# A change to a kernel

A Trainium2 kernel in raw Bass. Each change is traced through the code before it is run; then its result is given, and at the end why.

## The inputs

From the reference program:

~~~python
D_MODEL = 1024
BATCH = 1
SEQ = 256
DEPTH = 2
N_A_LAYERS = DEPTH // 2
N_B_LAYERS = DEPTH - N_A_LAYERS
PLE_DIM = 256
D_FF = 2816
EPS = 1e-6
N_SUBNORMS = 8
MLSTM_HEADS = 4
MLSTM_DV = D_MODEL // MLSTM_HEADS
MLSTM_DK = MLSTM_DV // 2
MLSTM_CHUNK = 128
MLSTM_QK_W = MLSTM_HEADS * MLSTM_DK
MLSTM_IN = 2 * MLSTM_QK_W + 2 * D_MODEL + 2 * MLSTM_HEADS
DIFF_HEAD_DIM = 64
DIFF_HEADS = D_MODEL // (2 * DIFF_HEAD_DIM)
Q_BLOCK = 128
DEPTH_2 = 1
N_HEADS = 16
HEAD_DIM = 64
ATTN_WIDTH = N_HEADS * HEAD_DIM
MOBA_BLOCK = 256
MOBA_TOPK = 3
MOBA_QBLOCK = 32
SSD_EXPAND = 2
SSD_INNER = SSD_EXPAND * D_MODEL
SSD_HEAD_DIM = 64
SSD_HEADS = SSD_INNER // SSD_HEAD_DIM
SSD_GROUPS = 8
SSD_STATE = 128
SSD_CONV = 4
SSD_CHUNK = 256
SSD_GN = SSD_GROUPS * SSD_STATE
SSD_CONV_CH = SSD_INNER + 2 * SSD_GN
PEER_HEADS = 8
PEER_NKEYS = 128
PEER_EXPERTS = PEER_NKEYS * PEER_NKEYS
PEER_QDIM = 256
PEER_TOPK = 16
PEER_TBLOCK = 128
N_BRANCH = 2
DEPTH_3 = 1
CHUNK = 64
D_RNN = 1280
def setup_inputs(seed=0):
    out = dict(first_inputs(seed))
    for name, value in second_inputs(seed + 1).items():
        if name != "x":
            out[name + "_2"] = value
    for name, value in third_inputs(seed + 2).items():
        if name != "x":
            out[name + "_3"] = value
    return out
def setup_inputs(seed=0):
    import zlib
    import numpy as np
    out = dict(_drawn_inputs(seed))
    spreads = {}
    factors = {'norm1_g_2': 6.719,
     'q_norm_g_2': 8.0,
     'k_norm_g_2': 8.0,
     'conv_b_2': 7.612,
     'd_skip_2': 28.792,
     'ssd_norm_g_2': 8.0,
     'norm2_g_2': 8.0,
     'w_peer_q_2': 3.027,
     'peer_keys1_2': 3.084,
     'peer_keys2_2': 3.102,
     'peer_u_2': 3.336,
     'peer_v_2': 3.048,
     'mix_norm_post_3': 16.594,
     'conv_a_b_3': 4.171,
     'b_rg_a_3': 64.0,
     'b_rg_x_3': 64.0,
     'b_merge_3': 64.0,
     'ffn_norm_post_3': 17.246,
     'conv_f_b_3': 26.649,
     'mix_norm_pre_3': 3.971,
     'ffn_norm_pre_3': 3.968}
    for name, (base, spread) in spreads.items():
        noise = np.random.default_rng([zlib.crc32(name.encode()), seed]).standard_normal(out[name].shape)
        drawn = base * np.exp(spread * noise) if base else spread * noise
        out[name] = jnp.asarray(drawn.astype(out[name].dtype))
    for name, factor in factors.items():
        out[name] = (out[name] * factor).astype(out[name].dtype)
    return out
~~~

## The kernel

This version passes the check below. Parts that the changes do not touch are left out, as marked.

~~~python
import math
from contextlib import ExitStack
import numpy as np
import concourse.bass as bass
from concourse import mybir
F32 = mybir.dt.float32
F32R = mybir.dt.float32r
BF16 = mybir.dt.bfloat16
U32 = mybir.dt.uint32
ALU = mybir.AluOpType
ACT = mybir.ActivationFunctionType
AX = mybir.AxisListType
# ... lines 13 to 17 left out
SELECTED = 72
# ... lines 19 to 38 left out
    def __init__(self, sem, at, known, step=1):
        self.sem, self.at, self.known, self.step, self.n, self.fresh = sem, at, known, step, 0, set()
    def mark(self, name=None):
        self.n += self.step
        if name is not None:
            if name in self.fresh:
                raise ValueError(f"{self.sem.name}: {name} twice")
            self.fresh.add(name)
            self.at[name] = self.n
        return self.sem, self.step
    def need(self, name):
        return self.sem, self.at[name] if self.known else self.at.get(name, 0)
    def last(self):
        return self.sem, self.n
class Banks:
    def __init__(self, ids, emptied):
        self.ids, self.emptied, self.n, self.turn, self.where = ids, emptied, 0, {}, {}
# ... lines 56 to 61 left out
        self.turn[b] = self.turn.get(b, 0) + 1
        self.where[name] = b, self.turn[b]
        return b
    def of(self, name):
        return self.where[name][0]
    def done(self, name):
        return self.emptied[self.where[name][0]], 1
    def gone(self, name):
        b, turn = self.where[name]
        return self.emptied[b], turn
# ... lines 72 to 74 left out
    def wait_ge(self, sem, value):
        if value > self.seen.get(sem.name, 0):
            self.h.wait_ge(sem, value)
            self.seen[sem.name] = value
# ... lines 79 to 81 left out
        for _ in range(self.steps):
# ... lines 83 to 85 left out
        for _ in range(n):
# ... lines 87 to 100 left out
    for _ in range(wait):
# ... lines 102 to 109 left out
    for _ in range(n):
# ... lines 111 to 114 left out
def bc(ap, shape):
    return ap.broadcast_to(shape)
def weight_chunks(d):
# ... lines 118 to 142 left out
    def gated(w, nf, width):
# ... lines 144 to 215 left out
def groups_of(n):
    def until(m):
        return min(max(m - FIRST_HOT, 0) * 64 // (LAST_HOT - FIRST_HOT), 64)
    return range(until(n), until(n + 1))
def hot_at(n):
# ... lines 221 to 226 stand in the diff
    "vec", "var", "row_sum", "xn_part", "x_sum", "x_var", "xn_low", "x_turned", "hid", "ffn_lo", "out_lo",
    "prob", "part", "chan",
    "act", "square", "x_square", "xn_high", "turn_hi", "hid_hi", "out_hi", "expd", "gated", "beside",
    "pow", "pool",
# ... lines 231 to 234 left out
class Program:
    def __init__(self, nc, d, out, mem, ctx, marks, known):
# ... lines 237 to 242 left out
        self.dma = {n: Signal(sem("dma_" + n), marks.setdefault(n, {}), known, 16) for n in DMAS}
# ... lines 244 to 248 left out
        self.aux = Banks([4, 5, 6, 7], emptied)
        self.left, self.right = Banks([1, 2], emptied), Banks([3, 0], emptied)
        self.late = Banks([3, 0, 1, 2], emptied)
        self.left.turn = self.right.turn = self.late.turn = self.main.turn
        self.full, self.row_read = {}, {}
        self.chunks, self.chunk_at = weight_chunks(d)
        self.pieces = [(c, i) for c, (_, _, ps) in enumerate(self.chunks) for i in range(len(ps))]
        self.last_piece = np.cumsum([len(ps) for _, _, ps in self.chunks]).tolist()
# ... lines 257 to 288 left out
        done = made = -1
        for n in range(len(self.pieces)):
# ... lines 291 to 294 left out
                done += 1
            made = min(done, n + AHEAD if made < 0 else made + (2 if n in down_of or made < n + AHEAD else 1))
# ... lines 297 to 304 stand in the diff
        for c in range(len(self.chunks)):
            free = [r for r in range(NRAW) if r < 2 or not u + SELECTED // 2 <= c < u + 66]
# ... lines 307 to 317 left out
    def ar(self, off, *shape):
        n = int(np.prod(shape))
        v = self.AR[:, off:off + n]
        if len(shape) == 2:
            v = v.rearrange("p (a b) -> p a b", b=shape[1])
        if len(shape) == 3:
            v = v.rearrange("p (a b c) -> p a b c", b=shape[1], c=shape[2])
        return v
# ... lines 326 to 329 left out
        o, _, p = COL[name]
# ... lines 331 to 343 left out
    def next_four(self, key):
        return self.first_after[key] + (9 if key in ("f01", "f11") else 3)
# ... lines 346 to 372 left out
    def decays(self, g):
        return self.ar(8192 + g % 4 * 1536, 4, 384)
    def gb(self, slot):
        return self.AR[:, 28672 + slot * 1024:28672 + (slot + 1) * 1024]
ROW_LOADS = ["f00", "ml", "f01", "p0", "f10", "df", "f11", "p1", "misc", "m3", "f3"]
# ... lines 378 to 391 left out
def tensor_engine(k):
    nc, ps, X, d = k.nc, k.ps, k.X, k.d
    mm, transpose = nc.tensor.matmul, nc.tensor.transpose
    pe, main, aux, s = On(nc.tensor), k.main, k.aux, k.s
    ident, identb, wide_banks = k.ident, k.identb, k.wide_banks
    mkq, mqk = (bc(k.mask[:, o:o + 128].unsqueeze(1), [128, 2, 128]) for o in (0, 128))
    def weights():
        n = pe.cur
        pe.cur += 1
        pe.go_on()
        pe.wait_ge(k.hi_made, n + 1)
        _, hi, lo = k.piece(n)
        return n, hi, lo
# ... lines 405 to 407 left out
        k.full[name] = s["mm"].last()
    def turn_half(key, prev, j, banks=aux, per=4):
# ... lines 410 to 422 left out
    def turned_x(key, banks=(aux, aux), per=4):
        def of(c, j=None, high=False):
            c0 = c - c % per
            if high:
                return [s["turn_hi"].need((key, j, c))]
            return [banks[i].gone((key, i, c0)) if c % per == per - 1 else s["x_turned"].need((key, i, c))
                    for i in ((0, 1) if j is None else (j,))]
        return of
    def turn(key, src, each, n=8, banks=main):
        for c0 in range(0, n, 8):
            cs = range(c0, c0 + 8, 2)
            banks = aux if c0 else banks
            for c in cs:
                b = banks.take(pe, (key, c))
                for j in range(2):
                    pe.wait_ge(*each(c, j))
                    for cc in range(2):
                        ins = transpose(ps[:, b, cc * 256 + j * 128:cc * 256 + j * 128 + 128],
                                        src[:, j, (c + cc) * 128:(c + cc + 1) * 128], ident[:])
                filled((key, c), ins)
    def turned(key, banks=main):
        def of(c):
            if c % 2 == 0:
                return [s["x_turned"].need((key, c))]
            return [(banks if c < 8 else aux).gone((key, c - c % 2))]
# ... lines 448 to 483 left out
    def turn_back(key, n, names, banks=main):
# ... lines 485 to 582 left out
    def small(key, n, M, ready):
        m, hi, lo = weights()
        b = main.take(pe, (key, "small"))
        for g in range(n):
            gs = slice(g * M, g * M + M)
# ... lines 588 to 603 left out
        k.full[key] = k.piece_read, n + 1
# ... lines 605 to 625 left out
    def gated(key, nf, ready, second=None, third=nothing):
# ... lines 627 to 653 left out
        for _ in range(n):
# ... lines 655 to 675 left out
    def mlstm(prev):
# ... lines 677 to 682 left out
        def decays():
            for _ in range(6):
                yield
            b = aux.take(pe, ("ml", "cols"))
            pe.wait_ge(*s["vec"].need("ml.rows"))
            for i, r in enumerate((a_, m_)):
                for j in range(2):
                    ins = transpose(ps[:, b, i * 256 + j * 128:i * 256 + j * 128 + 128],
                                    r[:, j * 128:(j + 1) * 128], ident[:])
            filled(("ml", "cols"), ins)
            yield
            for h in range(5):
                if h < 4:
                    b = aux.take(pe, ("ml", "w", h))
                    sel = bc(ident[:, h:h + 1], [128, 128])
                    mm(ps[:, b, 0:256], sel, nA, start=True, stop=False)
                    mm(ps[:, b, 256:384], sel, nA[:, 128:256], start=False, stop=False)
                    ins = mm(k.diagonal(b), identb[:], mkq, start=False, stop=True)
                    filled(("ml", "w", h), ins)
                    yield
                if h:
                    n = h - 1
                    b = aux.take(pe, ("ml", "p", n))
                    pe.wait_ge(*main.gone(("ml.k", 2)))
                    mm(ps[:, b, 0:256], kT[:, n, 0:128], qT[:, n, :], start=True, stop=True)
                    ins = mm(ps[:, b, 256:384], kT[:, n, 128:256], qT[:, n, 128:256],
                             start=True, stop=True)
                    filled(("ml", "p", n), ins)
                    yield
# ... lines 712 to 779 left out
    def turn_prob(name, D, need, banks=aux):
# ... lines 781 to 876 left out
    def mix2(prev):
# ... lines 878 to 884 left out
        def turn_qk():
            for _ in range(6):
                yield
            for i, z in enumerate((qt, kt)):
                for c in range(0, 8, 2):
                    b = aux.take(pe, ("m2.qk", i, c))
                    pe.wait_ge(*s["part"].need(("m2.qk", i)))
# ... lines 892 to 898 left out
        def score(h):
            q = k.half_q("m2", 6144, h // 2, h % 2)
            b = aux.take(pe, ("m2", "s", h))
            for i, c in ((0, 6), (1, 2), (1, 6)):
                pe.wait_ge(*aux.gone(("m2.qk", i, c)))
            mm(ps[:, b, 0:128], q[:, 0:128], kT[:, h // 2, 0:128], start=True, stop=True)
            ins = mm(ps[:, b, 128:384], q[:, 128:256], kT[:, h // 2, :], start=True, stop=True)
            filled(("m2", "s", h), ins)
        def attention():
            yield from turn_qk()
            yield from attend("m2", score, vv, qt, E_, dT, main.gone(("m2.v", 512, 1)),
# ... lines 910 to 912 left out
        tokens("m2.ga", 1024, X, rx)
        pe.finish()
# ... lines 915 to 932 stand in the diff
            b = aux.take(pe, ("m2.xs", f))
            pe.wait_ge(*s["act"].need(("m2.conv", f)))
            for q in range(2):
                for j in range(2):
                    ins = transpose(ps[:, b, j * 256 + q * 128:j * 256 + q * 128 + 128],
                                    m[:, q, j * 128:(j + 1) * 128], ident[:])
            filled(("m2.xs", f), ins)
# ... lines 940 to 947 left out
            if 4 <= f < 20:
                turn_x(f - 4)
# ... lines 950 to 971 stand in the diff
                    group(n)
                if n >= 2:
                    sums(n - 2)
            done = until
            if k0 == 0:
                bs = [k.left.take(pe, ("m2.gb", s0, j)) for j in range(2)]
            n, hi, lo = weights()
            rows_mm(bs, n, hi, lo, X, k0, 2, 512, k0 == 0, k0 == 6, rx).then_inc(k.piece_read, 1)
# ... lines 980 to 986 stand in the diff
                b = k.late.take(pe, ("m2.o", c))
                for j in range(2):
                    pe.wait_ge(*s["part"].need(("m2.o", s0, j)))
                    for cc in range(2):
                        ins = transpose(ps[:, b, cc * 256 + j * 128:cc * 256 + j * 128 + 128],
                                        mix[:, j, (c + cc) * 128:(c + cc + 1) * 128], ident[:])
# ... lines 993 to 1005 left out
    def peer(prev):
# ... lines 1007 to 1029 left out
        def selected():
            b0, b1 = aux.take(pe, ("pr", "sel", 0)), aux.take(pe, ("pr", "sel", 1))
            pe.wait_ge(*s["vec"].need("pr.sel"))
# ... lines 1033 to 1037 left out
        def weigh(g):
            b = aux.take(pe, ("pr.w", g))
            pe.wait_ge(*s["prob"].need(("pr.hot", g)))
# ... lines 1041 to 1060 left out
    def mix3(prev):
# ... lines 1062 to 1085 left out
        def score(h):
            q = k.half_q("m3", 17536, h // 2, h % 2)
            b = aux.take(pe, ("m3", "s", h))
            sel, less = k.sel[0:96, h:h + 1], k.sel[0:96, 32 + h:33 + h]
            pe.wait_ge(*main.gone(("m3.k", 6)))
            pe.wait_ge(*s["vec"].need("m3.cx"))
            mm(ps[:, b, 0:384], bc(less, [96, 128]), cx, start=True, stop=False)
            for o, n, q0 in ((0, 128, 0), (128, 256, 128)):
                mm(ps[:, b, o:o + n], cx[:, 128 + q0:256 + q0], bc(sel, [96, n]), start=False, stop=False)
                mm(ps[:, b, o:o + n], q[:, q0:q0 + 128], kT[:, h // 2, 0:n], start=False, stop=False)
            ins = mm(k.diagonal(b), identb[:], mqk, start=False, stop=True)
            filled(("m3", "s", h), ins)
# ... lines 1098 to 1143 left out
def sync_engine(k):
    nc, d, dma, s = k.nc, k.d, k.dma, k.s
    sp = On(nc.sync)
    load = nc.sync.dma_start
# ... lines 1148 to 1151 left out
    rows = {k.chunk_at["misc" if key == "misc" else "down " + key]: key for key in ROW_LOADS}
    for c, (shape, src, _) in enumerate(k.chunks):
# ... lines 1154 to 1179 left out
def gpsimd_engine(k):
    nc, d, dma, s = k.nc, k.d, k.dma, k.s
    gp = On(nc.gpsimd)
    load = nc.gpsimd.dma_start
    st, half = k.st, k.half
    def inverse_root(dst, src, need, name):
        gp.wait_ge(*need)
        nc.gpsimd.tensor_tensor(dst, src, half[:, 0:src.shape[1]], ALU.pow).then_inc(*s["pow"].mark(name))
    def lower(n):
        src, hi, lo = k.piece(n)
        gp.wait_ge(k.hi_made, n + 1)
        nc.gpsimd.tensor_tensor(lo, src, hi.bitcast(F32), ALU.subtract).then_inc(k.lo_pool, 1)
# ... lines 1192 to 1204 left out
    def normed(prev):
        for j in range(2):
            gp.wait_ge(*s["xn_low"].need((prev, j)))
            gp.wait_ge(*s["xn_high"].need((prev, j)))
# ... lines 1209 to 1212 left out
    cc = k.ar(18432, 64)
# ... lines 1214 to 1218 left out
    load(k.ar(13312, 2, 256), d["pT"][0]).then_inc(*dma["pin"].mark(0))
# ... lines 1220 to 1231 left out
    load(k.ar(13312, 2, 256), d["pT"][1]).then_inc(*dma["pin"].mark(1))
# ... lines 1233 to 1235 left out
    load(k.ar(10240, 384), d["kpack"][:, 512:896]).then_inc(*dma["dist_in"].mark("dist"))
    sm = k.ar(10624, 128)
    for i in range(2):
# ... lines 1239 to 1286 stand in the diff
    B0 = 88 * 256
    for j in range(2):
        load(k.ar(B0 - 2048 + 1024 * j, 8, 128), d["keys"][j]).then_inc(*dma["keys_in"].mark(j + 1))
    for n in range(1, SELECTED, 2):
        lower(k.u_first + n)
    OA, OB = k.hot()
    ih1, ih2, gw = k.xsel[:, 0:256], k.xsel[:, 256:512], k.xsel[:, 512:768]
    gp.wait_ge(*k.aux.gone(("pr", "sel", 1)))
    for need in k.chunk_halved(k.hot_after):
        gp.wait_ge(*need)
    for g in range(64):
        if g >= 2:
            gp.wait_ge(*k.full["pr.w", g - 2])
# ... lines 1300 to 1304 left out
    gp.wait_ge(*k.full["pr", "k", 111])
    gp.wait_ge(*dma["spilled"].need("x"))
    load(k.x, k.spill).then_inc(*dma["refilled"].mark("x"))
    residual("pr", False, True)
    normed("pr")
    for i in range(2):
        load(k.ar((17536, 20864)[i], 26, 128), d["rg"][i]).then_inc(*dma["rg_in"].mark(i))
    gp.wait_ge(*k.full["m3.ga", 2])
# ... lines 1313 to 1317 left out
def vector_engine(k):
    nc, ps, X, st, x, XN, d = k.nc, k.ps, k.X, k.st, k.x, k.XN, k.d
    v, main, aux, s, full = On(nc.vector), k.main, k.aux, k.s, k.full
    te = nc.vector
    step = s["vec"]
    v.made = 0
    col, half = k.col, k.half
    def low_to(m):
        while v.made <= min(m, len(k.pieces) - 1):
            if v.made not in k.on_pool:
                src, hi, lo = k.piece(v.made)
                v.wait_ge(k.hi_made, v.made + 1)
                te.tensor_tensor(lo, src, hi.bitcast(F32), ALU.subtract).then_inc(k.lo_made, 1)
            v.made += 1
    def weights():
        low_to(k.upto[v.cur] - 1)
        v.cur += 1
        v.go_on()
    def chained(ins, name=None):
        sem, by = step.mark(name)
        ins.then_inc(sem, by)
        v.wait_ge(*step.last())
# ... lines 1340 to 1351 left out
    def turned_x(key, dst, g, banks=(aux, aux), per=4):
        hi, lo = dst
        def of(j, tiles=range(8)):
            ts = slice(j * 128, (j + 1) * 128)
            for c in tiles:
                c0 = c - c % per
                b = banks[j].of((key, j, c0))
                v.wait_ge(*s["turn_hi"].need((key, j, c0 + per - 1)))
                te.scalar_tensor_tensor(lo[:, c, ts], ps[:, b, (c - c0) * 128:(c - c0) * 128 + 128], g(c),
                                        hi[:, c, ts].bitcast(F32), ALU.mult, ALU.subtract) \
                    .then_inc(*(banks[j].done((key, j, c0)) if c == c0 + per - 1 else s["x_turned"].mark((key, j, c))))
        return of
    def residual(key, src, banks, row, factor, more, arrive, pre=nothing):
# ... lines 1365 to 1599 left out
    def mlstm(prev):
        vx = k.ar(4096, 2, 4, 257)
        row = [k.AR[0:4, 6400 + 256 * i:6656 + 256 * i] for i in range(9)]
        li, lf, e, r0, r1, ones, F_, a_, A_ = row
        m_, nA = e, r0
        ym, wT, Pt = k.ar(9216, 2, 1024), k.ar(11264, 4, 384), k.ar(12800, 4, 384)
        cc = k.ar(18432, 64)
# ... lines 1607 to 1619 left out
        def decays():
            yield from gates()
            for _ in range(4):
                yield
            b = aux.of(("ml", "cols"))
            v.wait_ge(*full["ml", "cols"])
            te.tensor_copy(cc[:, 0:16].rearrange("p (r h) -> p r h", h=4),
                           ps[:, b, :].rearrange("p (r c) -> p r c", c=128)[:, :, 0:4]) \
                .then_inc(*aux.done(("ml", "cols")))
            yield
            for h in range(5):
                if h < 4:
                    yield
                if h:
                    n = h - 1
                    v.wait_ge(*full["ml", "p", n])
                    v.wait_ge(*aux.gone(("ml", "w", n)))
                    te.tensor_tensor(Pt[:, n, :], ps[:, aux.of(("ml", "p", n)), 0:384], wT[:, n, :], ALU.mult) \
                        .then_inc(*aux.done(("ml", "p", n)))
                    yield
# ... lines 1640 to 1664 left out
        for _ in range(4):
# ... lines 1666 to 1734 left out
    def prob_low(key, dT, banks=aux):
# ... lines 1736 to 1869 left out
    def mix2(prev):
# ... lines 1871 to 1886 left out
        def qk_norm():
# ... lines 1888 to 1901 left out
            for i, z in enumerate((qt, kt)):
# ... lines 1903 to 1905 left out
                for j in range(2):
# ... lines 1907 to 1911 left out
                    if j:
                        ins.then_inc(*s["part"].mark(("m2.qk", i)))
# ... lines 1914 to 1920 left out
                te.tensor_scalar(k.odd_heads("m2", c), two(b), col("qn", 1), None, ALU.mult)
# ... lines 1922 to 1936 left out
        def score(h):
            b = aux.of(("m2", "s", h))
            sl = Sb[:, h % 2, :]
            v.wait_ge(*full["m2", "s", h])
            v.wait_ge(*k.dma["dist_in"].need("dist"))
            if h >= 2:
                v.wait_ge(*s["expd"].need(("m2", h - 2)))
            te.scalar_tensor_tensor(sl, dist, -2.0 ** (-8.0 * (h + 1) / 16), ps[:, b, 0:384], ALU.mult, ALU.add) \
                .then_inc(*aux.done(("m2", "s", h)))
            negative_max(32 + 12 * (h % 3), lambda j: sl[:, 0:128] if j == 0 else sl[:, 128:384],
                         aux.gone(("m2", "s", h))).then_inc(*s["row_sum"].mark(("m2", h)))
# ... lines 1948 to 1955 left out
        gA, mix, zz = k.ar(23552, 2, 1024), k.ar(17408, 2, 1024), k.ar(19456, 2, 2048)
        def attn_out(c, j):
            v.wait_ge(*full["m2.ya", c, j])
            v.wait_ge(*s["gated"].need("m2.ga"))
# ... lines 1960 to 1962 left out
        xs, tmpc = k.ar(4096, 2, 2048), k.ar(15360, 6, 256)
        rw = [k.AR[0:96, 23552 + 256 * i:23808 + 256 * i] for i in range(6)]
        dt, e_, r0, r1, ones, ac = rw
        cc, cbs = k.ar(25088, 256), k.ar(25344, 2, 384)
# ... lines 1967 to 1969 left out
        te.tensor_scalar(dt, ps[0:96, main.of(("m2", "small")), 0:256], col("dtb"), None, ALU.add) \
            .then_inc(*main.done(("m2", "small")))
        def dt_rows():
            v.wait_ge(*s["act"].need("m2.e"))
            yield
# ... lines 1975 to 1980 stand in the diff
            chained(te.tensor_scalar(e_, dt, cc[0:96, 255:256], None, ALU.mult))
            yield
# ... lines 1983 to 1993 stand in the diff
            weights()
            m = tmpc[:, f // 2 % 3 * 2:f // 2 % 3 * 2 + 2, :]
            b = main.of(("m2.c", f))
            v.wait_ge(*s["turn_hi"].need(("m2.c", f)))
            for tap in (1, 2, 3):
                for q in range(2):
                    if tap > 1:
                        v.wait_ge(*step.need(("m2.c", f, tap - 1, q)))
# ... lines 2002 to 2004 left out
                    if tap < 3:
                        ins.then_inc(*step.mark(("m2.c", f, tap, q)))
            ins.then_inc(*main.done(("m2.c", f)))
# ... lines 2008 to 2025 stand in the diff
            for q in range(4):
                h = 4 * g + q
                hs = slice(h * 64, h * 64 + 64)
                ins = te.scalar_tensor_tensor(xs[:, :, hs], xs[:, :, hs], gv[:, 256 + h:257 + h],
                                              y[:, :, q * 64:q * 64 + 64], ALU.mult, ALU.add)
# ... lines 2031 to 2036 stand in the diff
            for j in range(2):
                n = 144 + 2 * g + j
                te.tensor_scalar(xs[:, j, gs], xs[:, j, gs], cc[:, n:n + 1], None, ALU.mult) \
                    .then_inc(*s["chan"].mark(("m2", g, j)))
        def moment(g):
            n = 2 * g
            v.wait_ge(*s["square"].need(("m2.y", g)))
# ... lines 2044 to 2065 stand in the diff
        gB, tt, mx = k.ar(15360, 2, 1024), k.ar(2048, 2, 512), k.pair(4096, 8)
        def ssd_out(c):
            for j in range(2):
                v.wait_ge(*full["m2.ys", c, j])
                v.wait_ge(*s["gated"].need("m2.gb"))
                te.tensor_tensor(tt[:, j, :], ps[:, k.late.of(("m2.ys", c, j)), :], gB[:, j, c:c + 512], ALU.mult) \
                    .then_inc(*k.late.done(("m2.ys", c, j)))
            for j in range(2):
                v.wait_ge(*k.late.gone(("m2.ys", c, j)))
                te.tensor_tensor(mix[:, j, c:c + 512], mix[:, j, c:c + 512], tt[:, j, :], ALU.add) \
                    .then_inc(*s["part"].mark(("m2.o", c, j)))
        def mixed(c):
            for f in (c // 128, c // 128 + 2):
                v.wait_ge(*s["out_hi"].need(("m2.o", f)))
                te.tensor_tensor(mx[1][:, f:f + 2, :], two(k.late.of(("m2.o", f))), mx[0][:, f:f + 2, :].bitcast(F32),
                                 ALU.subtract).then_inc(*k.late.done(("m2.o", f)))
# ... lines 2082 to 2089 left out
    def peer(prev):
# ... lines 2091 to 2094 left out
        for _ in range(4):
# ... lines 2096 to 2185 left out
        OA, _ = k.hot()
# ... lines 2187 to 2231 left out
        def part(t):
# ... lines 2233 to 2239 left out
    def mix3(prev):
# ... lines 2241 to 2244 left out
        for i, _ in enumerate(log1p(lm[0], lm[1], lm[2])):
# ... lines 2246 to 2250 left out
        def conv(f0):
# ... lines 2252 to 2262 left out
        for _ in range(4):
# ... lines 2264 to 2267 left out
        rw = [k.AR[0:96, 25216 + 256 * i:25472 + 256 * i] for i in range(4)]
        cum, e_, cumr, ones = rw
# ... lines 2270 to 2272 left out
        te.tensor_scalar(cum, ps[0:96, main.of(("m3", "small")), 0:256], col("fo"), None, ALU.add) \
# ... lines 2274 to 2331 left out
        for _ in cum_rows():
# ... lines 2333 to 2341 left out
        def score(h):
            b = aux.of(("m3", "s", h))
            negative_max(32 + 12 * (h % 3), lambda j: ps[:, b, 0:128] if j == 0 else ps[:, b, 128:384],
                         full["m3", "s", h]).then_inc(*s["row_sum"].mark(("m3", h)))
# ... lines 2346 to 2443 left out
    def scaled(j, h):
        hs = slice(h * 512, (h + 1) * 512)
        te.tensor_scalar(XN[:, j, hs], x[:, j, hs], st[:, 28 + j:29 + j], None, ALU.mult) \
            .then_inc(*s["xn_part"].mark(("in", j, h)))
# ... lines 2448 to 2499 left out
def scalar_engine(k):
    nc, ps, X, st, x, XN, d = k.nc, k.ps, k.X, k.st, k.x, k.XN, k.d
    a, main, aux, s, full = On(nc.scalar), k.main, k.aux, k.s, k.full
# ... lines 2503 to 2515 left out
    def weights():
        high_to(k.upto[a.cur])
        a.cur += 1
        a.go_on()
# ... lines 2520 to 2527 left out
    def turned_x(key, dst, g, banks=(aux, aux), per=4):
        def of(j, parts=range(0, 8, per)):
            ts = slice(j * 128, (j + 1) * 128)
            for c0 in parts:
                b = banks[j].of((key, j, c0))
                a.wait_ge(*full[key, j, c0])
                for c in range(c0, c0 + per):
                    act(dst[0][:, c, ts], ps[:, b, (c - c0) * 128:(c - c0) * 128 + 128], ACT.Copy, scale=g(c)) \
                        .then_inc(*s["turn_hi"].mark((key, j, c)))
        return of
    def residual(key, src, banks, row, factor, more, arrive, pre=nothing, mid=nothing):
# ... lines 2539 to 2719 left out
        act(dst, dst, ACT.Exp, scale=-1.0).then_inc(*s["act"].mark(name))
    def mlstm(prev):
# ... lines 2722 to 2725 left out
        cc = k.ar(18432, 64)
# ... lines 2727 to 2730 left out
        def decays():
            for _ in range(6):
                yield
            a.wait_ge(*aux.gone(("ml", "cols")))
            act(cc[:, 16:24], cc[:, 8:16], ACT.Exp, scale=-1.0).then_inc(*s["act"].mark("ml.em"))
            yield
            for h in range(5):
                if h < 4:
                    b = aux.of(("ml", "w", h))
                    a.wait_ge(*full["ml", "w", h])
                    act(wT[:, h, 0:256], ps[:, b, 0:256], ACT.Exp, bias=cc[:, h:h + 1])
                    act(wT[:, h, 256:384], ps[:, b, 256:384], ACT.Exp, bias=cc[:, 4 + h:5 + h]) \
                        .then_inc(*aux.done(("ml", "w", h)))
                    yield
                if h:
                    yield
# ... lines 2747 to 2756 left out
        for _ in range(4):
# ... lines 2758 to 2885 left out
    def attend(key, src, E_, yT, release):
# ... lines 2887 to 2894 left out
        def out_tiles(c):
            a.wait_ge(*full[key, "y", c])
            act(yT[0][:, c:c + 2, :], two(aux.of((key, "y", c))), ACT.Copy).then_inc(*s["out_hi"].mark((key, c)))
# ... lines 2898 to 2901 left out
    def mix2(prev):
        qt, kt, vv = k.ar(0, 2, 1024), k.ar(2048, 2, 1024), k.ar(4096, 2, 1024)
        Sb, E_, kT = k.ar(10752, 2, 384), k.ar(11520, 2, 384), k.ar(8192, 8, 256)
        zz, gA = k.ar(19456, 2, 2048), k.ar(23552, 2, 1024)
        tokens(lambda c, j: None, 1024)
        def qk_norm():
            for i, z in enumerate((qt, kt)):
                for j in range(2):
                    a.wait_ge(*main.gone(("m2." + "qk"[i], 512, j)))
                    a.wait_ge(*main.gone(("m2." + "qk"[i], 0, j)))
                    if i:
                        a.wait_ge(*s["vec"].need(("m2.red", 0, j)))
# ... lines 2914 to 2938 left out
        act(k.ar(23552, 2048), k.ar(23552, 2048), ACT.Sigmoid).then_inc(*s["gated"].mark("m2.ga"))
        a.wait_ge(*main.gone(("m2.z", 1536, 1)))
        for j in range(2):
            features(nothing, "m2.ya", 2)
            ins = act(zz[:, j, :], zz[:, j, :], ACT.Silu)
        ins.then_inc(*s["gated"].mark("m2.z"))
# ... lines 2945 to 2952 stand in the diff
            exp_neg_abs(e_, dt, "m2.e")
# ... lines 2954 to 2959 stand in the diff
            dst = m if f < 16 else (BT if f < 24 else CT)[:, f % 8:f % 8 + 2, :]
            a.wait_ge(*main.gone(("m2.c", f)))
            act(dst, m, ACT.Silu).then_inc(*s["act"].mark(("m2.conv", f)))
        def rows_x(f):
            a.wait_ge(*full["m2.xs", f])
            act(xs[:, :, f * 128:(f + 2) * 128], ps[:, aux.of(("m2.xs", f)), :].rearrange("p (j c) -> p j c", c=256),
                ACT.Copy).then_inc(*aux.done(("m2.xs", f)))
        a.begin(dt_rows(), 1)
        for f in range(0, 32, 2):
# ... lines 2969 to 2972 left out
            if f >= 6:
                a.wait_ge(*(full["m2.xs", f - 6] if f < 22 else s["act"].need(("m2.conv", f - 6))))
# ... lines 2975 to 2982 left out
        a.finish()
        silu(30)
# ... lines 2985 to 3015 stand in the diff
                    a.wait_ge(*full["m2.gb", c, j])
                    act(gB[:, j, c:c + 512], ps[:, k.left.of(("m2.gb", c, j)), :], ACT.Copy) \
                        .then_inc(*k.left.done(("m2.gb", c, j)))
        ssm(10)
        turned("m2.n", k.pair(8192, 16, lo=19456), lambda c: col("sn", c), n=16, banks=k.late)
        a.wait_ge(*k.left.gone(("m2.gb", 512, 1)))
        act(k.ar(15360, 2048), k.ar(15360, 2048), ACT.Sigmoid).then_inc(*s["gated"].mark("m2.gb"))
        def mixed(c):
            for f in (c // 128, c // 128 + 2):
                a.wait_ge(*full["m2.o", f])
                act(mx[0][:, f:f + 2, :], two(k.late.of(("m2.o", f))), ACT.Copy).then_inc(*s["out_hi"].mark(("m2.o", f)))
# ... lines 3027 to 3031 left out
    def peer(prev):
# ... lines 3033 to 3035 left out
        for _ in range(4):
            weights()
        split("pr.q")
        for f in range(4, 16):
# ... lines 3040 to 3044 left out
            act(qT[:, f, :], ps[:, main.of(("pr.q", f)), 256:512], ACT.Copy).then_inc(*s["beside"].mark(("pr.q", f)))
# ... lines 3046 to 3052 left out
        _, OB = k.hot()
# ... lines 3054 to 3092 left out
        def part(t):
# ... lines 3094 to 3105 left out
    def mix3(prev):
# ... lines 3107 to 3110 left out
        def conv(f0):
# ... lines 3112 to 3117 left out
        for _ in range(4):
# ... lines 3119 to 3128 left out
        rw = [k.AR[0:96, 25216 + 256 * i:25472 + 256 * i] for i in range(2)]
        cum, e_ = rw
# ... lines 3131 to 3133 left out
        for f in range(0, 10, 2):
            for i in range(2):
                b = main.of(("m3.rg", f, i))
                a.wait_ge(*full["m3.rg", f, i])
                for g in range(2):
                    ins = act((rr, ii)[i][:, f + g, :], ps[:, b, g * 256:g * 256 + 256], ACT.Sigmoid,
                              bias=col(("ra", "rx")[i], f + g))
# ... lines 3141 to 3313 left out
def memory(nc, ctx):
# ... lines 3315 to 3319 left out
    AR = sb("AR", [128, 32768])
# ... lines 3321 to 3333 left out
    return (raw, halves, AR, part_at, XX[:], XF, sb("cols", [128, NCOL]),
            sb("ident", [128, 128]), sb("identb", [128, 128], BF16), sb("sel", [128, 48], F32R), sb("iota", [128, 128]),
# ... lines 3336 to 3342 stand in the diff
def in_half(a):
    z = np.zeros_like(a)
    return np.concatenate([np.concatenate([a, z]), np.concatenate([z, a])], 1)
def constants():
    i = np.arange(128)
    ident = np.eye(128, dtype=np.float32)
# ... lines 3349 to 3371 left out
        "cb": tiles(z["conv_b_2"]), "mp": tiles(z["mix_norm_pre_3"]), "fp": tiles(z["ffn_norm_pre_3"]),
# ... lines 3373 to 3399 left out
    full = np.zeros((2, 1280, 1280), np.float32)
# ... lines 3401 to 3415 left out
~~~

## The check

Each version is built for the chip and then run in the instruction-level simulator with its race detector on. The run must end, and the outputs must be finite and agree with the reference within bounds. A version can fail by a data race, a semaphore race, a deadlock, NaN or inf, wrong values, a read of memory that it has not written, or a refusal by the build. The simulator fills memory that was never written with NaN and refuses most reads of bytes that still belong to an earlier tile. The race detector takes semaphore waits and drains, with what follows from them, as order. Queue order serves between TensorE's matmuls and transposes, except in the row-tile case below; on another engine it does not order a compute instruction's write after an earlier compute instruction's read, whatever the distance. It also counts as data races, when nothing orders them, two engines on one PSUM bank and 32-partition quadrant, reads included; two matmuls from different row tiles of one tiling mode into one bank and quadrant; and two Pool instructions in which different Q7 cores both read or both write the same 16 partitions, the cores being counted from each operand's start partition. A wait on an engine's compute instruction covers its earlier compute instructions. Most reads of SBUF or PSUM bytes last written under another tensor's name are refused, padding included.

## Change 1, to the kernel above

~~~diff
--- before.py
+++ after.py
@@ -221,6 +221,8 @@
     return (0,) if n == FIRST_HOT - 1 else [g for g in groups_of(n) if g]
 def weighed_before(f):
     return groups_of(f).stop
+SSM_STEPS = (0, 1, 2, 4, 5, 7, 8, 10)
+POOL_SCALED = 6
 BAND = [(o, i) for o in range(10) for i in range(10)
         if 128 * i < 80 * ((128 * o + 127) // 80 + 1) and 128 * i + 128 > 80 * (128 * o // 80)]
 SIGNALS = [
@@ -297,8 +299,7 @@
             self.upto.append(made)
         u = self.chunk_at["pr.u"]
         self.u_first = self.last_piece[u - 1]
-        self.misc_first = self.last_piece[self.chunk_at["misc"] - 1]
-        self.on_pool = [0] + [self.misc_first + n for n in range(1, 8, 2)] + [self.u_first + n for n in range(1, SELECTED, 2)] + [self.next_four("m3") - 1]
+        self.on_pool = [0] + [self.u_first + n for n in range(1, SELECTED, 2)] + [self.next_four("m3") - 1]
         self.slot, self.loads, self.before = [], [], []
         used = {r: None for r in range(NRAW)}
         count = {r: 0 for r in range(NRAW)}
@@ -915,18 +916,15 @@
         tokens("m2.ya", 1024, k.pair(13312, 8), lambda c: [aux.gone(("m2", "y", c - c % 2))])
         BT, CT = k.ar(0, 8, 256), k.ar(2048, 8, 256)
         xs, tmpc = k.ar(4096, 2, 2048), k.ar(15360, 6, 256)
-        rw = [k.AR[0:32, 23552 + 256 * i:23808 + 256 * i] for i in range(6)]
-        dt, ac = rw[0], rw[5]
+        shift = k.AR[0:32, 24320:24576]
         small("m2", 1, 96, rx)
         def dt_cols():
-            for _ in range(13):
+            for _ in range(16):
                 yield
             b = aux.take(pe, ("m2", "cols"))
-            pe.wait_ge(*s["vec"].need("m2.rows"))
-            for i, r in enumerate((dt, ac)):
-                for j in range(2):
-                    ins = transpose(ps[:, b, i * 64 + j * 32:i * 64 + j * 32 + 32],
-                                    r[:, j * 128:(j + 1) * 128], ident[0:32, 0:32])
+            pe.wait_ge(*s["vec"].need("m2.shift"))
+            for j in range(2):
+                ins = transpose(ps[:, b, j * 32:j * 32 + 32], shift[:, j * 128:(j + 1) * 128], ident[0:32, 0:32])
             filled(("m2", "cols"), ins)
         def turn_x(f):
             m = tmpc[:, f // 2 % 3 * 2:f // 2 % 3 * 2 + 2, :]
@@ -950,22 +948,22 @@
         pe.finish()
         def group(g):
             b = k.right.take(pe, ("m2", "cb", g))
-            pe.wait_ge(*s["act"].need(("m2.conv", 30)))
+            pe.wait_ge(*s["act"].need(("m2.conv", 24 + g - g % 2)))
             mm(ps[:, b, 0:256], BT[:, g, 0:128], CT[:, g, :], start=True, stop=True)
             ins = mm(ps[:, b, 256:384], BT[:, g, 128:256], CT[:, g, 128:256], start=True, stop=True)
             filled(("m2", "cb", g), ins)
         def sums(g):
             b = aux.take(pe, ("m2", "ssm", g))
+            pe.wait_ge(*s["prob"].need(("m2.L", g)))
             for h in range(4 * g, 4 * g + 4):
                 o, L = h % 4 * 64, k.decays(g)[:, h % 4, :]
                 hs = slice(h * 64, h * 64 + 64)
-                pe.wait_ge(*s["prob"].need(("m2.L", h)))
                 mm(ps[:, b, o:o + 64], L[:, 0:128], xs[:, 0, hs], start=True, stop=True)
                 mm(ps[:, b, 256 + o:320 + o], L[:, 128:256], xs[:, 0, hs], start=True, stop=False)
                 ins = mm(ps[:, b, 256 + o:320 + o], L[:, 256:384], xs[:, 1, hs], start=False, stop=True)
             filled(("m2", "ssm", g), ins)
         done = 0
-        for i, until in enumerate((2, 2, 3, 4, 6, 8, 10, 10)):
+        for i, until in enumerate(SSM_STEPS):
             s0, k0 = i // 4 * 512, i % 4 * 2
             for n in range(done, until):
                 if n < 8:
@@ -980,7 +978,8 @@
             if k0 == 6:
                 for j in range(2):
                     k.full["m2.gb", s0, j] = k.piece_read, n + 1
-        turn("m2.n", xs, lambda c, j: s["chan"].need(("m2", c // 2, j)), n=16, banks=k.late)
+        turn("m2.n", xs, lambda c, j: (s["pool"] if c // 2 < POOL_SCALED else s["chan"]).need(("m2", c // 2, j)),
+             n=16, banks=k.late)
         mix = k.ar(17408, 2, 1024)
         def turn_mix(s0):
             for c in (s0 // 128, s0 // 128 + 2):
@@ -1239,48 +1238,43 @@
         for j in range(2):
             o = 32 * i + 16 * j
             inverse_root(sm[:, 64 + o:80 + o], sm[:, o:o + 16], s["var"].need(("m2.qk", i)), ("m2.qk", i, j))
-    cc, xs, zz = k.ar(25088, 256), k.ar(4096, 2, 2048), k.ar(19456, 2, 2048)
+    cc, xs, ac = k.ar(25088, 256), k.ar(4096, 2, 2048), k.AR[0:32, 24832:25088]
     gp.wait_ge(*s["vec"].need("m2.rows"))
-    load(k.rows, k.AR[0:32, 24832:25088]).then_inc(*dma["rows_out"].mark("m2"))
+    load(k.rows[:, 0:256], ac).then_inc(*dma["rows_out"].mark())
+    load(k.rows[:, 256:384], ac[:, 128:256]).then_inc(*dma["rows_out"].mark("m2"))
     def spread(g):
-        rows, L = k.rows[4 * g:4 * g + 4, :], k.decays(g)
         if g == 0:
             gp.wait_ge(*dma["rows_out"].need("m2"))
         if g >= 4:
             gp.wait_ge(*k.full["m2", "ssm", g - 4])
-        load(L[:, :, 0:256], rows.partition_broadcast(128)).then_inc(*dma[f"decay_in{g % 4}"].mark())
-        load(L[:, :, 256:384], rows[:, 128:256].partition_broadcast(128)).then_inc(*dma[f"decay_in{g % 4}"].mark(g))
+        load(k.decays(g), k.rows[4 * g:4 * g + 4, :].partition_broadcast(128)).then_inc(*dma[f"decay_in{g % 4}"].mark(g))
     def masked(g):
         gp.wait_ge(*dma[f"decay_in{g % 4}"].need(g))
         for o in (0, 256):
             L = k.decays(g)[:, :, o:o + 128]
             ins = nc.gpsimd.affine_select(L, L, [[0, 4], [1, 128]], ALU.is_ge, NEG, base=0, channel_multiplier=-1)
         ins.then_inc(*s["pool"].mark(("m2.L", g)))
-    def scaled_by_z(g):
+    def scaled(g):
         gs = slice(g * 256, g * 256 + 256)
-        gp.wait_ge(*s["gated"].need("m2.z"))
-        gp.wait_ge(*k.aux.gone(("m2", "ssm", g)))
-        nc.gpsimd.tensor_tensor(xs[:, :, gs], xs[:, :, gs], zz[:, :, gs], ALU.mult).then_inc(*s["pool"].mark(("m2.y", g)))
-    def root(g):
-        n = 2 * g
-        inverse_root(cc[:, 144 + n:146 + n], cc[:, 128 + n:130 + n], s["var"].need(("m2.g", g)), ("m2.g", g))
+        gp.wait_ge(*s["pow"].need(("m2.g", g)))
+        for j in range(2):
+            n = 144 + 2 * g + j
+            nc.gpsimd.tensor_scalar(xs[:, j, gs], xs[:, j, gs], cc[:, n:n + 1], None, ALU.mult) \
+                .then_inc(*s["pool"].mark(("m2", g, j)))
     for g in range(4):
         spread(g)
     for g in range(4):
         masked(g)
-    lower(k.misc_first + 1)
-    lower(k.misc_first + 3)
-    for g in range(8):
+    for g in range(9):
         if g < 4:
             spread(g + 4)
-        scaled_by_z(g)
-        if g >= 1:
-            root(g - 1)
+        if g:
+            n = 2 * g - 2
+            inverse_root(cc[:, 144 + n:146 + n], cc[:, 128 + n:130 + n], s["var"].need(("m2.g", g - 1)), ("m2.g", g - 1))
+        if 1 <= g <= POOL_SCALED:
+            scaled(g - 1)
         if g < 4:
             masked(g + 4)
-        if g in (0, 2):
-            lower(k.misc_first + 5 + g)
-    root(7)
     residual("m2", False, True)
     normed("m2")
     load(k.spill, k.x).then_inc(*dma["spilled"].mark("x"))
@@ -1975,6 +1969,7 @@
             yield from log1p(e_, r0, r1)
             yield
             chained(te.scalar_tensor_tensor(dt, dt, 0.0, e_, ALU.max, ALU.add))
+            te.tensor_scalar(r0, dt, 1e-37, None, ALU.max).then_inc(*step.mark("m2.dt"))
             yield
             v.wait_ge(*s["act"].need("m2.al"))
             chained(te.tensor_scalar(cc[0:96, 255:256], cc[0:96, 255:256], -1.0, None, ALU.mult))
@@ -1983,11 +1978,14 @@
             chained(te.memset(ones, 1.0))
             te.tensor_tensor_scan(ac, ones, e_, 0.0, ALU.mult, ALU.add).then_inc(*step.mark("m2.rows"))
             yield
-            b = aux.of(("m2", "cols"))
+            yield
+            v.wait_ge(*s["act"].need("m2.ln"))
+            v.wait_ge(*step.need("m2.rows"))
+            te.tensor_tensor(r1, r0, ac, ALU.subtract).then_inc(*step.mark("m2.shift"))
+            yield
+            yield
             v.wait_ge(*full["m2", "cols"])
-            te.tensor_copy(cc[:, 0:64], ps[:, b, 0:64])
-            te.tensor_scalar(cc[:, 64:128], ps[:, b, 64:128], -1.0, None, ALU.mult) \
-                .then_inc(*aux.done(("m2", "cols")))
+            te.tensor_copy(cc[:, 64:128], ps[:, aux.of(("m2", "cols")), 0:64]).then_inc(*aux.done(("m2", "cols")))
         v.begin(dt_rows(), 1)
         for f in range(0, 32, 2):
             weights()
@@ -2008,18 +2006,12 @@
         v.finish()
         gv = k.gb(ROW_LOADS.index("misc") % 2)
         def group(g):
-            v.wait_ge(*full["m2", "cb", g])
-            te.tensor_copy(cbs[:, g % 2, :], ps[:, k.right.of(("m2", "cb", g)), 0:384]) \
-                .then_inc(*k.right.done(("m2", "cb", g)))
-        def decay(h):
-            L = k.decays(h // 4)[:, h % 4, :]
-            v.wait_ge(*s["act"].need(("m2.L", h)))
-            v.wait_ge(*k.right.gone(("m2", "cb", h // 4)))
-            for j, o in enumerate((slice(0, 256), slice(256, 384))):
-                ins = te.scalar_tensor_tensor(L[:, o], L[:, o], cc[:, 32 * j + h:32 * j + h + 1],
-                                              cbs[:, h // 4 % 2, o], ALU.mult, ALU.mult)
-            ins.then_inc(*s["prob"].mark(("m2.L", h)))
+            v.wait_ge(*s["act"].need(("m2.L", g)))
+            v.wait_ge(*k.right.gone(("m2", "cb", g)))
+            te.tensor_tensor(k.decays(g), k.decays(g), bc(cbs[:, g % 2, :].unsqueeze(1), [128, 4, 384]), ALU.mult) \
+                .then_inc(*s["prob"].mark(("m2.L", g)))
         def sums(g):
+            gs = slice(g * 256, g * 256 + 256)
             v.wait_ge(*full["m2", "ssm", g])
             v.wait_ge(*k.dma[f"gb{ROW_LOADS.index('misc') % 2}"].need("misc"))
             y = ps[:, aux.of(("m2", "ssm", g)), :].rearrange("p (j c) -> p j c", c=256)
@@ -2031,6 +2023,9 @@
             ins.then_inc(*aux.done(("m2", "ssm", g)))
             if g == 7:
                 k.row_read["misc"] = aux.gone(("m2", "ssm", g))
+            v.wait_ge(*aux.gone(("m2", "ssm", g)))
+            v.wait_ge(*s["gated"].need("m2.z"))
+            te.tensor_tensor(xs[:, :, gs], xs[:, :, gs], zz[:, :, gs], ALU.mult).then_inc(*s["part"].mark(("m2.y", g)))
         def scale(g):
             gs = slice(g * 256, g * 256 + 256)
             v.wait_ge(*s["pow"].need(("m2.g", g)))
@@ -2044,22 +2039,20 @@
             te.tensor_scalar(cc[:, 128 + n:130 + n], cc[:, 128 + n:130 + n], 1.0 / 256, 1e-6,
                              ALU.mult, ALU.add).then_inc(*s["var"].mark(("m2.g", g)))
         def ssm(n):
+            if n < 8:
+                group(n)
             if 2 <= n < 10:
                 sums(n - 2)
-            if n < 8:
-                group(n)
-                for h in range(4 * n, 4 * n + 4):
-                    decay(h)
             if 3 <= n < 11:
                 moment(n - 3)
-            if n >= 4:
+            if n - 4 >= POOL_SCALED:
                 scale(n - 4)
         done = 0
-        for until in (1, 2, 3, 4, 6, 8, 10, 10):
+        for until in SSM_STEPS:
+            weights()
             for n in range(done, until):
                 ssm(n)
             done = until
-            weights()
         ssm(10)
         ssm(11)
         turned("m2.n", k.pair(8192, 16, lo=19456), lambda c: col("sn", c), n=16, banks=k.late)
@@ -2945,8 +2938,8 @@
         features(nothing, "m2.ya", 4)
         BT, CT, xs, tmpc = k.ar(0, 8, 256), k.ar(2048, 8, 256), k.ar(4096, 2, 2048), k.ar(15360, 6, 256)
         rw = [k.AR[0:96, 23552 + 256 * i:23808 + 256 * i] for i in range(6)]
-        dt, e_ = rw[0], rw[1]
-        cc = k.ar(25088, 256)
+        dt, e_, r0 = rw[0:3]
+        cc, cbs = k.ar(25088, 256), k.ar(25344, 2, 384)
         weights()
         def dt_rows():
             a.wait_ge(*main.gone(("m2", "small")))
@@ -2954,6 +2947,10 @@
             for _ in range(8):
                 yield
             act(cc[0:96, 255:256], col("al"), ACT.Exp).then_inc(*s["act"].mark("m2.al"))
+            for _ in range(3):
+                yield
+            a.wait_ge(*s["vec"].need("m2.dt"))
+            act(r0, r0, ACT.Ln).then_inc(*s["act"].mark("m2.ln"))
             yield
         def silu(f):
             m = tmpc[:, f // 2 % 3 * 2:f // 2 % 3 * 2 + 2, :]
@@ -2985,31 +2982,41 @@
         act(st[:, 90:91], col("cb"), ACT.Exp)
         def decay(h):
             L = k.decays(h // 4)[:, h % 4, :]
-            a.wait_ge(*s["pool"].need(("m2.L", h // 4)))
+            act(L[:, 0:256], L[:, 0:256], ACT.Exp, bias=cc[:, 64 + h:65 + h])
+            return act(L[:, 256:384], L[:, 256:384], ACT.Exp, bias=cc[:, 96 + h:97 + h])
+        def group(g):
+            a.wait_ge(*s["pool"].need(("m2.L", g)))
             a.wait_ge(*aux.gone(("m2", "cols")))
-            act(L[:, 0:256], L[:, 0:256], ACT.Exp, bias=cc[:, 64 + h:65 + h])
-            act(L[:, 256:384], L[:, 256:384], ACT.Exp, bias=cc[:, 96 + h:97 + h]) \
-                .then_inc(*s["act"].mark(("m2.L", h)))
+            ins = [decay(h) for h in range(4 * g, 4 * g + 4)][-1]
+            ins.then_inc(*s["act"].mark(("m2.L", g)))
+        def score(g):
+            if g >= 2:
+                a.wait_ge(*s["prob"].need(("m2.L", g - 2)))
+            a.wait_ge(*full["m2", "cb", g])
+            act(cbs[:, g % 2, :], ps[:, k.right.of(("m2", "cb", g)), 0:384], ACT.Copy) \
+                .then_inc(*k.right.done(("m2", "cb", g)))
         def sums(g):
-            a.wait_ge(*s["pool"].need(("m2.y", g)))
+            a.wait_ge(*s["part"].need(("m2.y", g)))
             for j in range(2):
                 ins = act(XN[:, j, g % 4 * 256:g % 4 * 256 + 256], xs[:, j, g * 256:g * 256 + 256], ACT.Square,
                           accum_out=cc[:, 128 + j + 2 * g:129 + j + 2 * g])
             ins.then_inc(*s["square"].mark(("m2.y", g)))
         def ssm(n):
             if n < 8:
-                for h in range(4 * n, 4 * n + 4):
-                    decay(h)
+                score(n)
+            if n < 7:
+                group(n + 1)
             if 3 <= n < 11:
                 sums(n - 3)
         gB, mx = k.ar(15360, 2, 1024), k.pair(4096, 8)
         a.wait_ge(*s["act"].need(("m2.conv", 30)))
+        group(0)
         done = 0
-        for i, until in enumerate((1, 2, 3, 4, 6, 8, 10, 10)):
+        for i, until in enumerate(SSM_STEPS):
+            weights()
             for n in range(done, until):
                 ssm(n)
             done = until
-            weights()
             if i % 4 == 3:
                 c = i // 4 * 512
                 for j in range(2):
@@ -3336,7 +3343,7 @@
             sb("mask", [128, 256], BF16), sb("st", [128, 96]), xsel, first[:],
             ctx.enter_context(nc.psum_tensor("ps", [128, 8, 512], F32)),
             nc.dram_tensor("spill", (128, 2, 1024), F32, kind="Internal").ap(),
-            nc.dram_tensor("rows", (32, 256), F32, kind="Internal").ap())
+            nc.dram_tensor("rows", (32, 384), F32, kind="Internal").ap())
 def tiles(a, p=128):
     a = a.reshape(-1, a.shape[-1] // p, p)
     return a.transpose(2, 0, 1).reshape(p, -1)
~~~

### Trace

1. Hunks in order.
 - `SSM_STEPS` and `POOL_SCALED = 6` are new.
 - `on_pool` loses the four misc pieces.
 - TensorE `dt_cols`: 16 yields, two transposes of `shift` instead of four of `dt` and `ac`.
 - TensorE `group` waits per conv pair, `sums` waits once per group, and `turn` picks `pool` or `chan`.
 - GpSimd: two stores to `rows`, one load per spread, `scaled` replaces `scaled_by_z`, and the `lower` calls go.
 - VectorE `dt_rows`: clamp into `r0`, then `r1 = r0 - ac`, then one copy to `cc[:, 64:128]`.
 - VectorE `group` is one broadcast multiply, `sums` gains the z multiply, `scale` runs only for the last groups, and `weights()` moves ahead of the steps.
 - ScalarE: Ln of `r0`, decays per group, `cbs` copy from the right banks, `weights()` first.
 - DRAM `rows` becomes (32, 384).

2. Pieces. `on_pool` drops misc_first + 1, 3, 5, 7. The GpSimd program drops `lower(k.misc_first + 1)`, `+ 3`, and `lower(k.misc_first + 5 + g)` for g = 0, 2: exactly those four. `low_to` on VectorE makes any piece that is not in `on_pool`. Counts agree. Other uses of `misc_first`, if any, stand in lines left out.

3. Addresses of the rows. `rw[i]` starts at 23552 + 256i: `r0` 24064, `r1` 24320, `ones` 24576, `ac` 24832. `shift` is 24320:24576, which is `r1`, and GpSimd `ac` is 24832:25088. Both match. The clamp reads `dt` after a `chained` write, and that wait also covers every earlier VectorE use of `r0`. ScalarE waits `m2.dt`, then takes Ln in place. VectorE waits `m2.ln` and `m2.rows` before `r1`. TensorE waits `m2.shift`. In between `dt_rows` on VectorE touches `dt`, `cc`, `e_`, `ones` and `ac` only.

4. Algebra. The old factor was exp(ac_t − ac_s)·dt_s·CB. The new bias is ln dt_s − ac_s, then times CB: the same. Transpose j lands at `ps[:, b, j*32 + h]`, copied to `cc[64 + 32j + h]`. The biases are `cc[:, 64+h]` for the first 256 columns and `cc[:, 96+h]` for the last 128. They match. The clamp at 1e-37 keeps Ln finite (about −85), and masked entries still go to zero. The Trainium skill on ScalarE lets scale and bias feed any function; a missing table set would give garbage, but a compiler pass inserts the load.

5. Could the generators cross and block? ScalarE emits `m2.al` at its 9th step and `m2.ln` at its 12th. With L yields in `log1p` (left out), VectorE marks `m2.dt` at step 3+L, waits `al` at 4+L, waits `ln` at 7+L, and waits for the columns at 9+L. Formerly the columns came at 6+L against TensorE's 14th; now they come at 9+L against TensorE's 17th. The offset is unchanged, and L = 8 makes both equal. Then `m2.dt` at 11 precedes Ln at 12, and `m2.ln` at 12 precedes the wait at 15. ScalarE has issued `al` before it waits for `m2.dt`, so there is no inner cycle. L itself stands in lines left out, and the matched +3 shifts fit any L, so L = 8 is a guess.

6. Rows through DRAM. Stores `rows[:, 0:256]` and `rows[:, 256:384]` mark `rows_out` twice, and the name `m2` sits on the second, so the wait asks for both increments of 16. A count short of the total cannot pass it, which is what the Trainium skill on DMA demands. The load `[4, 384]` broadcast to 128 partitions fills `[128, 4, 384]`. The third part is `ac[:, 128:256]`, right for t in the second half. Each `decay_in` semaphore now has one 16 per group, and its wait follows through `mark(g)`. For g ≥ 4 the load waits `full["m2","ssm",g-4]`, behind TensorE's wait on `prob`, hence behind all writers of that slot.

7. `cbs`. ScalarE writes `cbs[:, g % 2]` after `full cb g` and, from g = 2, after `prob m2.L g-2`, VectorE's last read of the slot. VectorE waits `right.gone(cb g)`, which is ScalarE's increment. The PSUM bank therefore has one reader, and TensorE's next take waits for it. The broadcast operand is `[128, 1, 384]` to `[128, 4, 384]`, equal in shape to `decays(g)`.

8. TensorE inputs. `group(g)` needs BT[g] and CT[g]: conv 24 + g − g%2 covers CT's pair, and BT's conv came earlier on ScalarE. g = 7 gives 30, g = 0 gives 24. `sums(g)` reads xs from `rows_x`. The wait on `prob L0` leads through `act m2.L 0`, issued after every `rows_x`, and a wait on a compute instruction covers earlier compute instructions of that engine.

9. Deadlock walk. Steps give n: none; 0; 1; 2, 3; 4; 5, 6; 7; 8, 9. ScalarE: `group(0)`, then ssm(n) = score(n), group(n+1), sums(n−3).
 - n = 0: L0, cb0, L1 made; VectorE multiplies L0.
 - n = 3: group(4) needs pool L4, which needs full ssm 0, TensorE at n = 2 with L0. Then square y0 needs part y0, VectorE at n = 2.
 - n = 4: group(5) needs pool L5, whose GpSimd trip first takes pow 0, needing VectorE moment(0) at n = 3 and square y0 at ScalarE n = 3. Done earlier.
 - n = 6: group(7) needs pow 2, from moment(2) at n = 5, which needs square y2 at ScalarE n = 5, after group(6). group(6) needs pow 1 only. No cycle.

10. Does early `weights()` close a cycle? Before its piece in step i TensorE needs at most score(n−2). Step 3 needs score(1) from step 2; step 5 needs score(4) from step 4; step 7 needs score(7) from step 6. Always an earlier step, so even a ScalarE wait for the current piece's read would clear. The left banks at step 4 wait for ScalarE's gate copies at the end of step 3, which follow ssm(3); closed by step 9.

11. VectorE `sums`. The z multiply rewrites xs after `aux.gone(ssm g)`, its own last increment, and after `gated m2.z`. TensorE's reads of that group ended at `full`. ScalarE squares after `part`, VectorE moments after `square`, GpSimd roots after `var`. XN scratch for g+4 follows part y(g+4), which follows moment(g): ordered.

12. `scaled`. GpSimd g = 1..6 scales groups 0..5; VectorE scale(6) at n = 10 and scale(7) at n = 11. Together eight. GpSimd waits its own `pow`, so the [128,1] scalar has landed. The order pow → var → square → part covers the earlier xs accesses. All start at partition 0, so each core keeps its own partitions. The operands are SBUF only, legal for GpSimd. `turn` selects `pool` for c//2 < 6, with the same keys.

13. Reuse afterwards. The `m2.n` lo at 19456 overlays zz, now read by VectorE, and queue order would not protect that. VectorE's wait on square y7 in moment(7) rests on ScalarE's wait for part y7, covering all zz reads. The hi at 8192 overlays the decays; ScalarE's wait on part y7 follows full ssm 7. The gate at 15360 follows the kept wait on conv 30.

14. Forecast. No fault is met. The riskiest new access is the overwrite of zz by VectorE's low halves, closed by `v.wait_ge(*s["square"].need(("m2.y", g)))` at g = 7. What remains open is the hidden length of `log1p` and the hidden slot rules. The version is expected to pass.

Verdict before the run: it passes the check (chance of passing: 85 in 100).

### Result

The version passed the check.

## Why change 1 passed

A near version deadlocked:

~~~text
DeadlockException: Deadlock detected!
simulate(): machine quiescent with 20 timeline(s) still parked — deadlock:
  core 0 I-22550: parked on SemWait { wait: SyncWait { sync_type: semaphore, id: 115, ant_name: Some("square"), wait_mode: sem_ge_imm, wait_value: Some(53), wait_reg: None }, receive_overhead_ns: 7 }
  core 0 I-27897: parked on SemWait { wait: SyncWait { sync_type: semaphore, id: 125, ant_name: Some("pool"), wait_mode: sem_ge_imm, wait_value: Some(5), wait_reg: None }, receive_overhead_ns: 8 }
[cut]
~~~

From that version to this one:

~~~diff
--- before.py
+++ after.py
@@ -1266,13 +1266,14 @@
     for g in range(4):
         masked(g)
-    for g in range(8):
-        n = 2 * g
+    for g in range(9):
         if g < 4:
             spread(g + 4)
-        inverse_root(cc[:, 144 + n:146 + n], cc[:, 128 + n:130 + n], s["var"].need(("m2.g", g)), ("m2.g", g))
+        if g:
+            n = 2 * g - 2
+            inverse_root(cc[:, 144 + n:146 + n], cc[:, 128 + n:130 + n], s["var"].need(("m2.g", g - 1)), ("m2.g", g - 1))
+        if 1 <= g <= POOL_SCALED:
+            scaled(g - 1)
         if g < 4:
             masked(g + 4)
-        if g < POOL_SCALED:
-            scaled(g)
     residual("m2", False, True)
     normed("m2")
~~~

The easiest place to break is the GpSimd queue. It makes both the masked group 4 that ScalarE needs and the root of group 0, which needs ScalarE's squares. In `ssm(3)` ScalarE issues `score(3)`, `group(4)`, then `sums(0)`, so the wait for pool `("m2.L", 4)` stands ahead of the mark of square `("m2.y", 0)`. GpSimd must therefore reach `masked(4)` without waiting for var `("m2.g", 0)`.

`for g in range(9):` with `if g:` and `n = 2 * g - 2` gives that: trip 0 does `spread(4)` and `masked(4)` only, and root 0 comes in trip 1. Later trips hold too. `masked(7)` follows root 2, whose squares come in `ssm(5)`, while `group(7)` is in `ssm(6)`.

The near version called `inverse_root` for g = 0 before `masked(g + 4)`. Its message parks one instruction on `pool` at 5, which fits the mark after the four of `masked(0)` to `masked(3)`. It parks another on `square` at 53, likely VectorE's `moment(0)`. GpSimd's own wait on `var`, the third side of the cycle, is not among the printed lines. The rule comes from the code: each engine's queue blocks at its first unmet wait. The `scaled` call moved as well, but the root before `masked(4)` already closes the cycle.

On a chip. No chip run of this version is shown, and a pass in the simulator leaves that open.

The trace in hindsight. The forecast was right. Step 9 decided it, walking `group(4)`, `group(5)` and `group(7)` against the GpSimd trips. Its counts hold, though for L4 it names only "full ssm 0" and leaves unsaid that trip 0 takes no root.

Step 10 is false in "TensorE needs at most score(n−2)": `sums(n - 2)` also waits for VectorE's prob `("m2.L", n - 2)`. At n = 9 that is L7, made at n = 7 in step 6, so an earlier step still supplies it.

Step 5 rested on the hidden length of `log1p`, with L = 8 a guess; step 14 left the hidden slot rules open. The run settles that neither stops or spoils this build in the simulator. Step 14 ranked the zz overlay riskiest; the near run broke at the root's place instead.

To carry over. When one in-order queue both prepares later groups and finishes earlier ones, check for each trip that no wait for a finished result stands ahead of the preparation which the producer of that result waits for first, trip 0 above all.
